# A change to a kernel

A Trainium2 kernel in raw Bass. Each change is traced through the code before it is run; then its result is given, and at the end why.

## The inputs

From the reference program:

~~~python
D_MODEL = 1024
BATCH = 1
SEQ = 1024
DEPTH = 1
MEM_LEN = 256
C_CONV = D_MODEL
CONV_WIDTH = 31
SB_HEADS = 16
SB_HEAD_DIM = D_MODEL // SB_HEADS
D_ATT = SB_HEADS * SB_HEAD_DIM
N_BRANCHES = 2
D_IN = 2 * C_CONV + 3 * D_ATT + N_BRANCHES * D_MODEL
Q_BLOCK = 128
XA_HEADS = 4
XA_HEAD_DIM = D_MODEL // XA_HEADS
PEER_HEADS = 8
PEER_KEYS = 128
PEER_EXPERTS = PEER_KEYS * PEER_KEYS
PEER_QDIM = 256
PEER_HALF = PEER_QDIM // 2
PEER_TOPK = 16
TOK_BLOCK = 128
EPS = 1e-6
kernel_name = "hybrid_conv_stickbreak_peer_block"
_drawn_inputs = setup_inputs
def setup_inputs(seed: int = 0) -> dict:
    key = jax.random.key(seed)
    ks = jax.random.split(key, 26)
    def nrm(k, shape, scale):
        return jax.random.normal(k, shape, jnp.float32) * scale
    def gain(k, shape):
        return 1.0 + 0.01 * jax.random.normal(k, shape, jnp.float32)
    L = DEPTH
    return {
        "x": nrm(ks[0], (BATCH, SEQ, D_MODEL), 1.0),
        "mem": nrm(ks[1], (BATCH, MEM_LEN, D_MODEL), 1.0),
        "norm_mix_g": gain(ks[2], (L, D_MODEL)),
        "w_in": nrm(ks[3], (L, D_MODEL, D_IN), D_MODEL ** -0.5),
        "b_gate": nrm(ks[4], (L, N_BRANCHES * D_MODEL), 0.1),
        "conv_dw_w": nrm(ks[5], (L, CONV_WIDTH, C_CONV), CONV_WIDTH ** -0.5),
        "conv_dw_b": nrm(ks[6], (L, C_CONV), 0.02),
        "conv_ln_g": gain(ks[7], (L, C_CONV)),
        "conv_ln_b": nrm(ks[8], (L, C_CONV), 0.02),
        "w_conv_out": nrm(ks[9], (L, C_CONV, D_MODEL), C_CONV ** -0.5),
        "w_attn_out": nrm(ks[10], (L, D_ATT, D_MODEL), D_ATT ** -0.5),
        "w_out": nrm(ks[11], (L, D_MODEL, D_MODEL), D_MODEL ** -0.5),
        "norm_xattn_g": gain(ks[12], (L, D_MODEL)),
        "norm_mem_g": gain(ks[13], (L, D_MODEL)),
        "w_xq": nrm(ks[14], (L, D_MODEL, D_MODEL), D_MODEL ** -0.5),
        "w_xkv": nrm(ks[15], (L, D_MODEL, 2 * D_MODEL), D_MODEL ** -0.5),
        "w_xo": nrm(ks[16], (L, D_MODEL, D_MODEL), D_MODEL ** -0.5),
        "norm_ffn_g": gain(ks[17], (L, D_MODEL)),
        "w_peer_q": nrm(ks[18], (L, D_MODEL, PEER_HEADS * PEER_QDIM), D_MODEL ** -0.5),
        "peer_sub_keys": nrm(ks[19], (L, 2, PEER_KEYS, PEER_HALF), PEER_HALF ** -0.5),
        "peer_u": nrm(ks[20], (L, PEER_EXPERTS, D_MODEL), D_MODEL ** -0.5),
        "peer_v": nrm(ks[21], (L, PEER_EXPERTS, D_MODEL), PEER_HEADS ** -0.5),
        "norm_final_g": gain(ks[22], (D_MODEL,)),
    }
def setup_inputs(seed=0):
    import zlib
    import numpy as np
    out = dict(_drawn_inputs(seed))
    spreads = {}
    factors = {'norm_mix_g': 4.025,
     'conv_ln_g': 5.307,
     'conv_ln_b': 3.843,
     'norm_xattn_g': 8.0,
     'norm_mem_g': 8.0,
     'norm_ffn_g': 26.352,
     'norm_final_g': 31.792}
    for name, (base, spread) in spreads.items():
        noise = np.random.default_rng([zlib.crc32(name.encode()), seed]).standard_normal(out[name].shape)
        drawn = base * np.exp(spread * noise) if base else spread * noise
        out[name] = __import__('jax').numpy.asarray(drawn.astype(out[name].dtype))
    for name, factor in factors.items():
        out[name] = (out[name] * factor).astype(out[name].dtype)
    return out
~~~

## The kernel

This version passes the check below. Parts that the changes do not touch are left out, as marked.

~~~python
from contextlib import ExitStack
import numpy as np
import concourse.bass as bass
from concourse import mybir
P = 128
D = 1024
T = 1024
M = 256
NC = D // P
NT = T // P
H = 512
TAPS = 31
PAD = TAPS - 1
PAIRS_PER_HEAD = 6
QUERY_AT = 3
TAIL_PAIRS = 5
# ... lines 17 to 19 left out
PH = 8
# ... lines 21 to 24 left out
GATE_SCALE = 32768.0
GT = 3
HALF = (384, 256)
TD = sum(HALF)
DENSE = (slice(0, HALF[0]), slice(HALF[0], TD))
ND = NT - GT
# ... lines 31 to 33 left out
SLOTS = 8
# ... lines 35 to 53 left out
    def sem(self, name, start=0):
        self.sems.append(self.nc.alloc_semaphore(name=f"{self.tag}_{name}"))
        if start:
            self.nc.gpsimd.sem_inc(self.sems[-1], start)
        return self.sems[-1]
# ... lines 59 to 82 left out
        nc.scalar.activation(self.rstd, self.rstd, ACT.Exp, scale=-0.5).then_inc(self.rooted, 1)
# ... lines 84 to 113 left out
def three_pass(nc, out, terms, first=True, last=True):
# ... lines 115 to 122 left out
        self.raw, self.hi, self.lo = buffers
        self.loaded = [m.sem(f"w_loaded{s}", start=16 * loads) for s in range(2)]
        self.hi_made, self.lo_made = m.sem("whi_made", start=ready), m.sem("wlo_made", start=ready)
# ... lines 126 to 128 left out
    def load(self, sync, stream, n, slot, first=False):
# ... lines 130 to 142 left out
def mixer_phase(nc, carry, front, wide, weights, y_total, gates, xT, gain, wstream, w_next, conv_w, y_out, attn_out, gate_out, gate_consts):
    with Phase(nc, "mix") as m:
# ... lines 145 to 292 left out
            def body(j, par, jj, more):
                nj, npar, njj = following(j, par, jj)
                for c in range(2, more):
                    n, _, slot = chunk(nj, npar, njj, c)
                    w.load(sync, wstream, n, slot)
                if not more:
                    next_stage()
                sync.wait_ge(conv_step, TAPS * j + TAPS)
                sync.dma_start(y_out[:, ds(j, 1), :], ybuf[:, par:par + 1, :]).then_inc(y_stored[par], 16)
                if not more:
                    sync.wait_ge(logit_stored[0], 33)
                    for s in range(2):
                        sync.dma_start(gates.gate[:, s], gate_out[:, 0, s]).then_inc(gates_loaded, 16)
                    for dst, src in zip((gates.gb, gates.lng, gates.lnb), gate_consts):
                        sync.dma_start(dst[:], src).then_inc(gates_loaded, 16)
                    sync.wait_ge(next_low, 2)
                    sync.dma_start(w.raw[:, 1], w_next[3]).then_inc(next_loaded[3], 16)
                if more:
                    store_logits(nj)
                if more:
                    sync.wait_ge(o_copied, 4 * j + 4 + 1)
                    sync.dma_start(attn_out[:, ds(j, 1), :], oT[:, par:par + 1, :]).then_inc(o_stored[par], 16)
# ... lines 315 to 322 left out
        def _(pool):
# ... lines 324 to 342 left out
            def body(j, par, jj, more):
                for i in range(NCELL):
                    if masked[i]:
                        for s in range(2):
                            mask(s, sp_raw, sp, sp_done, j, i)
                    low_part(pool, nc.gpsimd, j, 0, i)
                    for g in ends[i - 1] if i else ():
                        c, h = GROUPS[g]
                        if c != "turn" and h == 1 and c + 2 < more:
                            n, _, slot = chunk(*following(j, par, jj), c + 2)
                            w.split_low(pool, n, slot)
                    if masked[i]:
                        for s in range(2):
                            mask(s, wt_raw, wt, wt_done, j, i)
                    if not more and i in NEXT_AT:
                        n = NEXT_AT.index(i)
                        pool.wait_ge(next_high, n + 1)
                        nc.gpsimd.tensor_tensor(w.lo[:, n], w.raw[:, n], w.hi[:, n].bitcast(F32), ALU.subtract).then_inc(next_low, 1)
            pairs(pool, body)
        @block.scalar
        def _(act):
# ... lines 364 to 418 left out
            def body(j, par, jj, more):
                for i in range(NCELL):
                    a, n = col0[i], NCELL * j + i
                    for s in range(2):
                        act.wait_ge(sp_done[s], n + 1)
                        act.wait_ge(sp_used[s], n + 1)
                        nc.scalar.activation(sp_hi[:, s, a:H], sp[:, s, a:H], ACT.Copy).then_inc(sp_hi_made[s], 1)
                    if more and i:
                        for g in ends[i - 1]:
                            evict(*following(j, par, jj), g, more)
                    if not more and i in ATTN_HIGH_AT:
                        k = ATTN_HIGH_AT[i]
                        act.wait_ge(a_loaded[k % 2], 16 * (k // 2 + 1))
                        nc.scalar.activation(ahi[:, k], part[:, k % 2], ACT.Copy).then_inc(ahi_made, 1)
                    if not more and i in NEXT_AT:
                        slot = NEXT_AT.index(i)
                        act.wait_ge(next_loaded[slot], 16)
                        nc.scalar.activation(w.hi[:, slot], w.raw[:, slot], ACT.Copy).then_inc(next_high, 1)
                    if not more and i and closes[i - 1]:
                        outputs(j, par, jj, cells[i - 1][0], NCELL * j + i, more)
                    if more or i < NCELL - 1:
                        log_part(n + 1, col0[(i + 1) % NCELL])
                    for s in range(2):
                        act.wait_ge(lw_done[s], n + 1 + 1)
                        act.wait_ge(pv_done[s], n + 1)
                        ins = nc.scalar.activation(wt[:, s, a:H], lw[:, s, a:H], ACT.Exp)
                        ins.then_inc(wt_raw[s] if masked[i] else wt_done[s], 1)
                    if more and i and closes[i - 1]:
                        outputs(j, par, jj, cells[i - 1][0], NCELL * j + i, more)
                outputs(j, par, jj, 1, NCELL * j + NCELL, more)
# ... lines 449 to 463 left out
        def _(dve):
# ... lines 465 to 488 left out
            def qk_low(j, par, g):
# ... lines 490 to 492 left out
                high, low = ((q_hi, q_lo), (k_hi, k_lo))[c - 2]
# ... lines 494 to 536 left out
            def body(j, par, jj, more):
# ... lines 538 to 578 left out
        def _(pe):
            pe.wait_ge(const_made, 6)
            squares.sum(nc, pe, ones)
            def first_chunks():
# ... lines 583 to 586 left out
                for k in range(NC + 2):
                    for n, kk in ((0, k), (1, k - 2)):
# ... lines 589 to 591 left out
                        for h in range(2):
                            hs = slice(h * H, h * H + H)
                            mm = three_pass(nc, (gemm, zps)[n][:, h], [(w.hi[:, n, kk], w.lo[:, n, kk], hhi[:, kk, hs], hlo[:, kk, hs])],
                                            first=(kk == 0), last=(kk == NC - 1))
                            if kk == NC - 1:
                                mm.then_inc(group_done, 1)
            def project(j, par, jj, u):
# ... lines 599 to 610 left out
                n, _, slot = chunk(j, par, jj, c)
# ... lines 612 to 614 left out
                for k in range(k0, k0 + NC // 2):
                    mm = three_pass(nc, gemm[:, h], [(w.hi[:, slot, k], w.lo[:, slot, k], hhi[:, k, hs], hlo[:, k, hs])],
                                    first=(k == 0), last=(k == NC - 1))
# ... lines 618 to 660 left out
            def begin(n, k):
# ... lines 662 to 666 left out
                for h in range(2):
                    hs = slice(h * H, h * H + H)
                    three_pass(nc, carry[:, 2 * n + h], [(w.hi[:, n, k], w.lo[:, n, k], ahi[:, k, hs], alo[:, k, hs])],
                               first=(k == 0), last=False)
# ... lines 671 to 676 left out
            def body(j, par, jj, more):
                for i in range(NCELL):
                    for s in range(2):
                        if i < NCELL - 1:
                            z_cell(j, par, s, i + 1)
                        elif more:
                            z_cell(j + 1, 1 - par, s, 0)
                    for s in range(2):
                        add_own(j, s, i)
                    if more:
                        for u in halves(2 * i):
                            project(*following(j, par, jj), u)
                    if not more and i in BEGIN_AT:
                        begin(0, BEGIN_AT[i])
                    if not more and i == NCELL - 1:
                        begin(1, 0)
                    for s in range(2):
                        add_rest(j, s, i)
                    if more:
                        for u in halves(2 * i + 1):
                            project(*following(j, par, jj), u)
                    for s in range(2):
                        weigh(j, par, s, i, more)
                if not more:
                    for k in range(1, NC - 1):
                        begin(1, k)
# ... lines 703 to 713 left out
        self.hi, self.lo = [m.at(f"mem_{part}", [P, NC, M], F32R, at + 8192 * i) for i, part in enumerate(("hi", "lo"))]
# ... lines 715 to 718 left out
def merge_phase(nc, carry, front, wide, weights, y_total, gates, memory, xT, y_in, gate_in, wstream, half_out, x_out,
                memT, mem_gain, x_gain, w_next):
    with Phase(nc, "merge") as m:
# ... lines 722 to 750 left out
        product = m.sem("product")
# ... lines 752 to 769 left out
        def _(sync):
# ... lines 771 to 819 left out
        def _(pool):
            nc.gpsimd.memset(ones[:], 1.0).then_inc(ones_made, 1)
            pairs(pool, lambda n, i, s: w.split_low(pool, n, s), 1, NC + 1)
            def next_split_low(i):
                raw, high, low = next_w[i]
# ... lines 825 to 834 left out
        def _(pe):
            def chunk(n, s, xhi, xlo, made=None, between=None, k0=0):
                w.ready(pe, n)
                for h in range(2):
                    pe.wait_ge(bank_read, n * 2 + (h + 1))
                    hs = slice(h * H, h * H + H)
                    for k in range(k0, NC):
                        if made and h == 0:
                            pe.wait_ge(made, k + 1)
                        mm = three_pass(nc, banks[:, 2 * s + h], [(w.hi[:, s, k], w.lo[:, s, k], xhi[:, k, hs], xlo[:, k, hs])],
                                        first=(k == 0), last=(k == NC - 1))
# ... lines 846 to 876 left out
        def _(act):
# ... lines 878 to 915 left out
            def next_split_high(i):
                raw, high, _ = next_w[i]
# ... lines 918 to 945 left out
        def _(dve):
# ... lines 947 to 975 left out
            def scale(k0, k1):
# ... lines 977 to 979 left out
            def low(k0, k1):
                for k in range(k0, k1):
                    dve.wait_ge(zhi_made, k + 1)
                    nc.vector.tensor_tensor(zlo[:, k], xy[:, k], zhi[:, k].bitcast(F32), ALU.subtract).then_inc(zlo_made, 1)
# ... lines 984 to 1039 left out
def cross_attention_phase(nc, carry, front, wide, weights, memory, pairs, x_in, wstream, x_out, pairs_in, keysT, ffn_gain):
    with Phase(nc, "xattn") as m:
        HC = NC // XH
        MT = M // P
        S = NT // 2
        STEPS = XH * S
# ... lines 1046 to 1053 left out
        SLOTS = [(w.raw[:, 0], w.hi[:, 0], w.lo[:, 0], w.loaded[0]), (w.raw[:, 1], w.hi[:, 1], w.lo[:, 1], w.loaded[1]),
# ... lines 1055 to 1070 left out
        turned = m.ps("turned", [P, 2, MT, 2 * P])
# ... lines 1072 to 1092 left out
        def keys_high(act, n):
            raw, high, _, loaded = SLOTS[slot_of(n)]
            act.wait_ge(loaded, n // 3 * 16 + 16)
            nc.scalar.activation(high[:], raw[:], ACT.Copy).then_inc(w.hi_made, 1)
        def keys_low(eng, of, n):
            raw, high, low, _ = SLOTS[slot_of(n)]
# ... lines 1099 to 1101 left out
        def _(sync):
            sync.dma_start(x_in[:, NC - 1], xq[:, NC - 1]).then_inc(last_stored, 16)
            for n in range(4, KV + 2):
                raw, _, _, loaded = SLOTS[slot_of(n)]
# ... lines 1106 to 1127 left out
        def _(pool):
# ... lines 1129 to 1147 left out
        def _(pe):
# ... lines 1149 to 1159 left out
            for n in range(KV):
                w.ready(pe, n)
                pe.wait_ge(bank_read, n + 1)
                _, high, low, _ = SLOTS[slot_of(n)]
                for k in range(NC):
                    mm = three_pass(nc, gemm[:, n % 2, 0:M], [(high[:, k], low[:, k], mhi[:, k], mlo[:, k])],
                                    first=(k == 0), last=(k == NC - 1))
# ... lines 1167 to 1170 left out
            def project(n, slot, made=None):
                w.ready(pe, n)
                for h in range(2):
                    pe.wait_ge(bank_read, n * 2 + (h + 1 - KV))
                    hs = slice(h * H, h * H + H)
                    for k in range(NC):
                        if made and h == 0:
                            pe.wait_ge(made[0], made[1](k))
                        mm = three_pass(nc, gemm[:, h], [(w.hi[:, slot, k], w.lo[:, slot, k], hhi[:, k, hs], hlo[:, k, hs])],
                                        first=(k == 0), last=(k == NC - 1))
# ... lines 1181 to 1188 left out
            def turn(u):
# ... lines 1190 to 1230 left out
        def _(act):
# ... lines 1232 to 1234 left out
            def values(k):
                act.wait_ge(v_turned, k + 1)
                nc.scalar.activation(v[:, :, k * P:k * P + P], turned[:, k % 2, :, 0:P], ACT.Copy).then_inc(v_made, 1)
# ... lines 1238 to 1257 left out
            with act.Fori(NC, 3 * NC // 2) as i:
                for s in range(2):
                    n = i * 2 + s
                    for h in range(2):
                        act.wait_ge(group_done, n * 2 + (h + 1 - KV))
                        nc.scalar.activation(xq[:, ds(n - KV, 1), h * H:h * H + H].rearrange("p a t -> p (a t)"), gemm[:, h],
                                             ACT.Copy, scale=1.0 / 16).then_inc(bank_read, 1)
                    w.split_high(act, n + 2, i - 2, s)
            def copy_turned(u):
# ... lines 1267 to 1270 left out
                nc.scalar.activation(pT[:, :, 2 * s * P:2 * s * P + 2 * P], turned[:, u % 2], ACT.Copy).then_inc(pT_made, 1)
# ... lines 1272 to 1297 left out
            for k in range(NC):
# ... lines 1299 to 1304 left out
                if k == 1:
                    for g in range(4):
                        act.wait_ge(pair_loaded[g // 2], 16)
                        nc.scalar.activation(pairs.hi[:, g], pairs.raw[:, g], ACT.Copy).then_inc(pair_high, 1)
        @block.vector
        def _(dve):
# ... lines 1311 to 1315 left out
            def h_low(k):
                dve.wait_ge(hhi_made, k + 1)
                nc.vector.tensor_tensor(hlo[:, k], xq[:, k], hhi[:, k].bitcast(F32), ALU.subtract).then_inc(hlo_made, 1)
# ... lines 1319 to 1364 left out
            def sum_square(i):
# ... lines 1366 to 1369 left out
                nc.vector.tensor_tensor(x_total[:, hs], x_total[:, hs], sq[:, i % 2, 0:H], ALU.add).then_inc(x_summed, 1)
            for k in range(NC):
                for h in range(2):
                    x = xq[:, k, h * H:h * H + H]
                    dve.wait_ge(group_done, (3 * NC + k) * 2 + (h + 1 - KV))
                    nc.vector.tensor_tensor(x, x, gemm[:, h], ALU.add).then_inc(bank_read, 1)
# ... lines 1376 to 1378 left out
class PairBuffers:
    SIZE = 43 * 1024
    def __init__(self, m, at):
        KB = 1024
        self.at = at
        self.raw_low, self.raw = [m.at(name, [P, 4, D], dt, at + 48 * KB) for name, dt in (("raw_low", F32R), ("raw", F32))]
        self.hi = m.at("pair_hi", [P, 4, D], F32R, at + 64 * KB)
# ... lines 1386 to 1388 left out
class Picks:
    def __init__(self, m, at, front_at):
# ... lines 1391 to 1395 left out
        self.rows = [m.at(f"rows{t}", [P, PH * TOPK], U32, at + (5632, 7680, 34304)[t]) for t in range(GT)]
        kept_at = front_at + 16 * TD
        self.coef = m.at("coef", [P, GT, PH * TOPK], F32, kept_at)
        self.row = m.at("row", [P, GT, PH * TOPK], U32, kept_at + GT * PH * TOPK * 4)
        self.small_at = at + 101888
class TileProducts:
    def __init__(self, m, nc, pairs, h_hi, h_lo, out, pairs_in):
        self.nc, self.out, self.pairs_in = nc, out, pairs_in
        self.h_hi, self.h_lo = h_hi, h_lo
        m.sb("tiles", [P, 12 * 1024])
        assert (nc.sbuf_base + 31) // 32 * 32 == pairs.at + 48 * 1024
        m.sb("pairs", [P, pairs.SIZE // 4])
# ... lines 1408 to 1414 stand in the diff
    def dense(self, c):
        return self.out[:, c, 0:TD]
    def load(self, sync, x):
        sync.wait_ge(self.done, 2 * x - 6)
        sync.dma_start(self.raw[:, x % 4], self.pairs_in[x // 2, :, x % 2].rearrange("p c n -> p (c n)")
                       ).then_inc(self.loaded[x % 4], 16)
    def high(self, act, x, turn, s):
# ... lines 1422 to 1431 stand in the diff
        return (self.hi[:, s, kp], self.raw_low[:, s, kp], self.h_hi[:, b, k % 4, 0:width], self.h_lo[:, b, k % 4, 0:width])
    def first_pair(self, pe, made):
        for k in range(NC):
            pe.wait_ge(made, k + 1)
            for c in range(4):
# ... lines 1437 to 1445 stand in the diff
        mm.then_inc(self.done, 1)
    def take(self, act, n, x, c, h, kind):
        act.wait_ge(self.done, x * 2 + (h + 1))
        if h == 0:
            act.wait_ge(self.freed[c], n * 16 + 1)
        if kind is None:
            self.nc.scalar.activation(self.out[:, c, DENSE[h]], self.ps[:, 2 * c + h, 0:HALF[h]], ACT.Gelu_apprx_tanh
                                      ).then_inc(self.read, 1)
        else:
            self.nc.scalar.activation(self.out[:, c, h * H:h * H + H], self.ps[:, 2 * c + h], ACT.Copy).then_inc(self.read, 1)
def pair_kinds():
    kinds = [0]
    for hd in range(PH):
        for i in range(PAIRS_PER_HEAD):
            kinds.append(hd + 1 if i == QUERY_AT and hd < PH - 1 else None)
    return kinds + [None] * TAIL_PAIRS
def select_phase(nc, h_hi, h_lo, front, pairs, tiles, picks, tail_stored, x_out, pairs_in, a_out, x2t, u_stream, u_rows):
    with Phase(nc, "select") as m:
        K = TOPK
        KINDS = pair_kinds()
        N = len(KINDS)
# ... lines 1467 to 1473 left out
        res = front[:, 6144:9216].rearrange("p (r t h k) -> p r t h k", r=3, t=NT, h=PH)
# ... lines 1475 to 1477 left out
        pr = TileProducts(m, nc, pairs, h_hi, h_lo, out, pairs_in)
# ... lines 1479 to 1499 left out
        turned = scps[:].rearrange("p c (b x) n -> p (c b) (x n)", b=2)
# ... lines 1501 to 1529 left out
        PICKS = GT * K
        def heads(eng, body):
            body(0, True, False)
            with eng.Fori(1, PH - 1) as hd:
                body(hd, False, False)
            body(PH - 1, False, True)
        def pair_of(hd, i):
            return hd * PAIRS_PER_HEAD + (1 + i)
        def tile_of(hd, j):
            return hd * (2 * PAIRS_PER_HEAD) + (2 + j), hd * (PAIRS_PER_HEAD // 2) + (2 + j) // 4, (2 + j) % 4
        def kind_of(i, last):
            return 0 if i == QUERY_AT and not last else None
        @block.sync
        def _(sync):
            sync.dma_start(x_out[:, NC - 1], xT[:, NC - 1]).then_inc(x_stored, 16)
            u = 0
            for n, kind in enumerate(KINDS):
                for c in range(2):
                    x = 2 * n + c
                    if x + 4 < 2 * N:
                        pr.load(sync, x + 4)
# ... lines 1551 to 1553 left out
                    if n == N - 2 and c == 0:
                        sync.dma_start(tiles.raw[0][:], u_stream[0]).then_inc(ahead_loaded[0], 16)
                    if kind is None:
                        sync.wait_ge(pr.read, 2 * x + 2)
                        sync.dma_start(a_out[u], pr.dense(c)).then_inc(pr.freed[c] if n < N - 1 else tail_stored, 16)
                        u += 1
            sync.wait_ge(dotted, SLOTS + PH * PICKS)
            sync.dma_start(tiles.raw[1][:], u_stream[1]).then_inc(ahead_loaded[1], 16)
            for c in range(2):
                sync.wait_ge(pr.freed[c], 16 * (N - 1) + 1)
# ... lines 1564 to 1566 left out
        def _(pool):
            nc.gpsimd.iota(iota16[:], pattern=[[1, K]], base=0, channel_multiplier=0,
                           allow_small_or_imprecise_dtypes=True).then_inc(made, 1)
            nc.gpsimd.iota(fifteen[:].rearrange("p t k -> p (t k)"), pattern=[[0, NT * K]], base=K - 1, channel_multiplier=0).then_inc(made, 1)
            pool.wait_ge(x2t_stored, 16)
            def fetch(hd, k):
                t, j, s = k % GT, k // GT, k % SLOTS
                if k == 0:
                    pool.wait_ge(rows_made, hd * (2 * GT) + 2 * GT)
                pool.wait_ge(dotted, hd * PICKS + (k + 1))
# ... lines 1577 to 1589 stand in the diff
        @block.tensor
        def _(pe):
            for h in range(2):
                nc.tensor.matmul(pr.ps[:, h], ones[:], x_total[:, h * H:h * H + H], start=True, stop=True).then_inc(sum_done, 1)
            def cross(g, turned_sem, copied):
                if g >= 2:
                    pe.wait_ge(copied, g - 1)
                for k in range(NC):
# ... lines 1598 to 1603 left out
            pr.first_pair(pe, hlo_made)
# ... lines 1605 to 1607 left out
            def scores(n, hd):
                if isinstance(hd, int) and hd == 0:
# ... lines 1610 to 1612 left out
                for c in range(2):
                    pe.wait_ge(pr.read, n * 4 + (2 * c + 2))
                    for t in range(NT):
                        mm = nc.tensor.matmul(scps[:, c, t], out[:, c, TILE_AT[t]:TILE_AT[t] + P], keys[:, c], start=True, stop=True)
                    mm.then_inc(pr.freed[c], 16)
            def turn(g):
                r, b = g // 2, g % 2
                if g >= 4:
                    pe.wait_ge(high_read, g - 3)
                for x in range(HALF[b] // P):
                    mm = nc.tensor.transpose(turned[:, g % 4, x * P:x * P + P],
                                             res[:, r, HALF[0] // P * b + x].rearrange("p h k -> p (h k)"), ident[:])
# ... lines 1625 to 1634 stand in the diff
                            scores(pair_of(hd, QUERY_AT), hd + 1)
            heads(pe, body)
# ... lines 1637 to 1643 stand in the diff
                    for g in range(4):
                        turn(g)
                if j == 4:
                    pe.wait_ge(gate_made, PH + 1)
                    for g in range(4, 6):
                        turn(g)
        @block.scalar
        def _(act):
# ... lines 1652 to 1662 left out
            def tile(n, x, c, kind, following=None):
                for h in range(2):
                    pr.take(act, n, x, c, h, kind)
                if following:
                    pr.high(act, *following)
# ... lines 1668 to 1672 left out
            def copy_scores(hd):
                for c in range(2):
                    act.wait_ge(pr.freed[c], hd * (16 * PAIRS_PER_HEAD) + ((16 * (QUERY_AT + 1 - PAIRS_PER_HEAD)) + 17)
                                if not (isinstance(hd, int) and hd == 0) else 17)
# ... lines 1677 to 1681 left out
            def body(hd, first, last):
                for j in range(2 * PAIRS_PER_HEAD):
                    i = j // 2
                    x = tile_of(hd, j)[0]
                    if j == 0 and first:
                        copy_scores(0)
                    if j == 1 and not first:
                        exponent(hd - 1)
                    if j == 2 * QUERY_AT + 2 and not last:
                        copy_scores(hd + 1)
                    tile(pair_of(hd, i), x, j % 2, kind_of(i, last), tile_of(hd, j + 4))
            heads(act, body)
            def turned_high(g):
                r, b = g // 2, g % 2
                act.wait_ge(turn_done, g + 1)
                nc.scalar.activation(parts[:, r, DENSE[b]], turned[:, g % 4, 0:HALF[b]].unsqueeze(2).to_broadcast([P, HALF[b], 2]), ACT.Copy,
                                     scale=(1.0, 1.0, GATE_SCALE)[r]).then_inc(high_read, 1)
# ... lines 1699 to 1710 left out
            act.wait_ge(kept, PH)
            nc.scalar.activation(dots_of[:], dots_of[:], ACT.Gelu_apprx_tanh).then_inc(bent, 1)
            for i in range(2):
                act.wait_ge(ahead_loaded[i], 16)
                nc.scalar.activation(tiles.hi[i][:], tiles.raw[i][:], ACT.Copy).then_inc(tile_high, 1)
# ... lines 1716 to 1719 left out
        def _(dve):
# ... lines 1721 to 1728 left out
            def h_low(k):
                dve.wait_ge(hhi_made, k + 1)
                b = k // 4 * 2
                tt(h_lo[:, b:b + 2, k % 4], xT[:, k].rearrange("p (n t) -> p n t", n=2), h_hi[:, b:b + 2, k % 4].bitcast(F32),
                   ALU.subtract).then_inc(hlo_made, 1)
# ... lines 1734 to 1745 left out
            def gates(hd):
                dve.wait_ge(exp_made, hd + 1)
                nc.vector.tensor_reduce(total[:], expv[:], AX.X, ALU.add).then_inc(gate_step, 1)
# ... lines 1749 to 1766 left out
            def candidates():
                for at, row, rows, width in SECTIONS:
                    tt(cand[:, :, at:at + rows * width].rearrange("p t (a b) -> p t a b", b=width),
                       top[:, 0, :, row:row + rows].unsqueeze(3).to_broadcast([P, NT, rows, width]),
                       top[:, 1, :, 0:width].unsqueeze(2).to_broadcast([P, NT, rows, width]), ALU.add).then_inc(cand_made, 1)
# ... lines 1772 to 1784 left out
            def positions(hd):
                tt(shifted[:], best[:], best[:, :, 0:1].to_broadcast([P, NT, K]), ALU.subtract).then_inc(shift_made, 1)
# ... lines 1787 to 1796 left out
                nc.vector.tensor_scalar(rowf[:, 0], rowf[:, 0], -17.0, 0.0, ALU.add, ALU.max).then_inc(partf_made, 1)
# ... lines 1798 to 1817 left out
            def hits_halve(hd):
                dve.wait_ge(hit_step, hd * 4 + 2)
                tt(halved, hit[:, :, :, 0:8], hit[:, :, :, 8:16], ALU.add).then_inc(hit_step, 1)
            def hits_quarter(hd):
                dve.wait_ge(hit_step, hd * 4 + 3)
                tt(quartered, halved[:, :, :, 0:4], halved[:, :, :, 4:8], ALU.add).then_inc(hit_step, 1)
            def hits_sum(hd):
                dve.wait_ge(hit_step, hd * 4 + 4)
                nc.vector.tensor_reduce(res[:, 0:2, :, ds(hd, 1), :].rearrange("p r t a k -> p r t (a k)"),
                                        quartered.rearrange("p (r t) a b -> p r t a b", r=2), AX.X, ALU.add).then_inc(hit_summed, 1)
            def rows(hd):
                dve.wait_ge(hit_summed, hd + 2)
                for t in range(GT):
                    one, two = [res[:, c, ND + t, ds(hd, 1), :].rearrange("p a k -> p (a k)") for c in range(2)]
                    for dst in (row_now[:, t], picks.rows[t][:, ds(hd * K, K)]):
                        nc.vector.scalar_tensor_tensor(out=dst, in0=one, scalar=float(KEYS), in1=two, op0=ALU.mult, op1=ALU.add
                                                       ).then_inc(rows_made, 1)
            def dots(hd, a, b):
                for k in range(a, b):
                    t, j, s = k % GT, k // GT, k % SLOTS
                    dve.wait_ge(row_loaded[s], hd * (16 * PICKS // SLOTS) + (16 * (k // SLOTS) + 16))
                    nc.vector.scalar_tensor_tensor(out=picks.slots[s][:], in0=picks.slots[s][:], scalar=1.0, in1=picks.h[:, t],
                                                   op0=ALU.mult, op1=ALU.mult, accum_out=dot_now[:, t, j:j + 1]).then_inc(dotted, 1)
            def keep(hd):
                dve.wait_ge(dotted, hd * PICKS + (PICKS + SLOTS))
                nc.vector.tensor_copy(dots_of[:, :, ds(hd * K, K)], dot_now[:]).then_inc(kept, 1)
            def body(hd, first, last):
# ... lines 1845 to 1917 stand in the diff
                hs = DENSE[b]
# ... lines 1919 to 1929 stand in the diff
            turned_low(4)
            turned_low(5)
            dots(PH - 1, 8 * TAIL_PAIRS, PICKS)
            keep(PH - 1)
            dve.wait_ge(bent, 1)
            dve.wait_ge(gate_made, PH + 1)
            for t in range(GT):
                tt(picks.coef[:, t], dots_of[:, t], res[:, 2, ND + t].rearrange("p h k -> p (h k)"), ALU.mult).then_inc(coef_made, 1)
                nc.vector.tensor_copy(picks.row[:, t], picks.rows[t][:]).then_inc(coef_made, 1)
class FirstTiles:
    ROOM = 35 * 1024
    def __init__(self, m, at):
# ... lines 1942 to 1944 left out
        self.raw = [m.at(f"uraw{i}", [P, NC, P], F32, place) for i, place in enumerate(places)]
        self.hi = [m.at(f"uhi{i}", [P, NC, P], F32R, at + 16384 + 4096 * i) for i in range(2)]
class Experts1:
    def __init__(self, nc, m, tiles, h_hi, h_lo, u_stream, a_out, ps):
        self.nc, self.h_hi, self.h_lo, self.u_stream, self.a_out = nc, h_hi, h_lo, u_stream, a_out
        self.lo, self.raw, self.hi = tiles.lo, tiles.raw, tiles.hi
        self.out = [m.at(f"ugelu{i}", [P, HALF[0]], F32, tiles.at + (4096, 6144, 32768)[i]) for i in range(3)]
        self.ps = ps
        self.loaded = [m.sem(f"u_loaded{s}", start=16 if s < 2 else 0) for s in range(3)]
        self.hi_made, self.lo_made = m.sem("uhi_made", start=2), m.sem("ulo_made", start=1)
# ... lines 1955 to 1961 left out
    def store(self, sync, tile0, n, h):
        sync.wait_ge(self.gelu, 2 * n + h + 1)
        s = (2 * n + h) % 3
        sync.dma_start(self.a_out[tile0 + n, :, DENSE[h]], self.out[s][:, 0:HALF[h]]).then_inc(self.stored[s], 16)
    def split_high(self, act, n):
# ... lines 1967 to 1969 left out
        self.nc.scalar.activation(self.hi[n % 2][:], self.raw[n % 3][:], ACT.Copy).then_inc(self.hi_made, 1)
    def split_low(self, pool, n):
        pool.wait_ge(self.hi_made, n + 1)
        self.nc.gpsimd.tensor_tensor(self.lo[n % 3][:], self.raw[n % 3][:], self.hi[n % 2][:].bitcast(F32), ALU.subtract
                                     ).then_inc(self.lo_made, 1)
    def product(self, pe, n, h):
        pe.wait_ge(self.lo_made, n + 1)
        if n:
            pe.wait_ge(self.gelu, 2 * n + h - 1)
        mm = three_pass(self.nc, self.ps[:, h, 0:HALF[h]], [(self.hi[n % 2][:, k], self.lo[n % 3][:, k],
                                                             self.h_hi[:, k // 4 * 2 + h, k % 4, 0:HALF[h]],
                                                             self.h_lo[:, k // 4 * 2 + h, k % 4, 0:HALF[h]]) for k in range(NC)])
        mm.then_inc(self.done, 1)
    def activate(self, act, n, h):
        act.wait_ge(self.done, 2 * n + h + 1)
        s, before = (2 * n + h) % 3, (2 * n + h) // 3
        if before:
            act.wait_ge(self.stored[s], 16 * before)
        self.nc.scalar.activation(self.out[s][:, 0:HALF[h]], self.ps[:, h, 0:HALF[h]], ACT.Gelu_apprx_tanh).then_inc(self.gelu, 1)
def spread_value_phase(nc, h_hi, h_lo, tiles, picks, tail_stored, h_hi_at, front, front_at, u_stream, a_out, g_out, x_in, v_stream, final_gain, out,
                       v_rows, x2t, gain_rows, picked_out):
    with Phase(nc, "spread") as m:
        B = 16
        NB = B // 4
        STEPS = P // B
        N = ND * STEPS
# ... lines 1996 to 2005 left out
        m.sb("first", [P, tiles.ROOM // 4])
# ... lines 2007 to 2015 left out
        E = 4
        NG = KEYS // E
        NQ = 4
        QC = NC // NQ
# ... lines 2020 to 2036 left out
        def product_of(k, h):
            q, turn = k // QC, k % QC
# ... lines 2039 to 2076 left out
        def order(tt, half, step):
            first, between, rest = halves(tt)
# ... lines 2079 to 2087 left out
        def groups(eng, body, last, first=True):
# ... lines 2089 to 2112 left out
        def _(sync):
# ... lines 2114 to 2124 left out
            def beside(half):
                if half == -1:
                    sync.wait_ge(gated, 2 * N)
                    sync.wait_ge(one1_made, N)
                    sync.wait_ge(g_done, N * NB)
# ... lines 2130 to 2182 left out
        def _(pool):
# ... lines 2184 to 2189 left out
            def fetch(g, par, s):
                if s == 0:
                    pool.wait_ge(listed, g * 2 + 2)
                pool.wait_ge(picked, g * SV + (s + 1 + GT))
                pool.sem_inc(slot_held, 1)
                t, j = s % GT, s // GT
                nc.gpsimd.indirect_dma_start(v_slots[s][:], None, v_rows, bass.IndirectOffsetOnAxis(row_of[:, par, t, j:j + 1], 0)
                                             ).then_inc(row_loaded[s], 16)
            def body(g, par):
                opening = isinstance(g, int) and g == 0
                if opening:
                    pool.wait_ge(stored, 16 * NS * ND)
                    pool.wait_ge(ex.done, 2 * TILES)
                    pool.wait_ge(vhi_made, 3)
                    for s in range(3):
                        pool.wait_ge(ex.stored[s], 16 * (2 * TILES // 3))
                for s in range(SV):
                    fetch(g, par, s)
            groups(pool, body, body)
        @block.vector
        def _(dve):
# ... lines 2211 to 2218 left out
            for n in range(N):
# ... lines 2220 to 2225 left out
                high, low = pairwise(gate[b][:, 0]), pairwise(gate[b][:, 1])
# ... lines 2227 to 2239 left out
            def add(g, w):
# ... lines 2241 to 2253 left out
            def low(g, q):
                dve.wait_ge(vhi_made, g * NQ + (q + 1))
                split_low(nc.vector, vlo[q][:], vraw[:, q], vhi[:, q]).then_inc(vlo_made, 1)
# ... lines 2257 to 2261 left out
            def body(g, par, following=True):
                for w in range(SG):
                    if isinstance(g, int) and g == 0 and w % QG == 1:
                        dve.wait_ge(x_loaded[w // QG], 32)
                    if w % 2:
                        add(g, w)
                    for s in range(PICKED[w], PICKED[w + 1]):
                        weigh_pick(g, par, s)
                    if following and w % 3 == 0 and w // 3 < E:
                        weigh(g + 1, 1 - par, w // 3)
                    if following and w % 3 == 2 and w // 3 < E:
                        split(g + 1, 1 - par, w // 3)
                    if w == 4:
                        low(g, 3)
                    if following and w in LOWS:
                        low(g + 1, LOWS.index(w))
# ... lines 2278 to 2340 left out
        def _(pe):
# ... lines 2342 to 2357 left out
            def body(g, par):
                opening = isinstance(g, int) and g == 0
                for w in range(SG):
                    q, d, h = w // QG, w % 2, w // 2 % 2
                    if w % QG == 0:
                        pe.wait_ge(vhi_made, g * NQ + (q + 1))
                        pe.wait_ge(vlo_made, g * NQ + (q + 1))
                    if d:
                        pe.wait_ge(added, g * AG + (2 * q + h + 1))
                    hs, dp = token_half[h], slice(d * P, d * P + P)
                    for e in range(E):
                        if w == 0:
                            pe.wait_ge(ahi_made, g * E + (e + 1))
                            pe.wait_ge(alo_made, g * E + (e + 1))
                        mm = three_pass(nc, product_of(q * QC + d, h),
                                        [(vhi[:, q, e, dp], vlo[q][:, e, dp], ahi[par][:, e, hs], alo[par][:, e, hs])],
                                        first=(e == 0 and (d == 1 or (opening and (h == 0 or q % 2 == 0)))), last=(d == 1 and e == E - 1))
                    mm.then_inc(o_done, 1)
# ... lines 2376 to 2378 left out
            def last(g, par):
                for w in range(SG):
# ... lines 2381 to 2388 left out
                    for e in range(E):
# ... lines 2390 to 2392 left out
                        mm = three_pass(nc, product_of(k, h), [(vhi[:, q, e, dp], vlo[q][:, e, dp], ahi[par][:, e, token_half[h]],
                                                                alo[par][:, e, token_half[h]])],
                                        first=(d == 1 and e == 0), last=(e == E - 1 and (d == 1 or h == 0 or q % 2 == 1)))
# ... lines 2396 to 2402 left out
        def _(act_eng):
# ... lines 2404 to 2449 left out
            def body(g, par):
                list_picks(g, par)
                for e in range(E):
                    weighted_high(g, par, e)
                    if e > 0:
                        values(g, e - 1)
                values(g, NQ - 1)
# ... lines 2457 to 2478 left out
def build(nc, a, out, picked_out):
# ... lines 2480 to 2485 left out
    with ExitStack() as tensors:
# ... lines 2487 to 2503 left out
        h_hi, h_lo = [tensors.enter_context(nc.sbuf_tensor(name, [P, 4, 4, H], F32R)) for name in ("h_hi", "h_lo")]
# ... lines 2505 to 2563 left out
~~~

## The check

Each version is built for the chip and then run in the instruction-level simulator with its race detector on. The run must end, and the outputs must be finite and agree with the reference within bounds. A version can fail by a data race, a semaphore race, a deadlock, NaN or inf, wrong values, a read of memory that it has not written, or a refusal by the build. The simulator fills memory that was never written with NaN and refuses most reads of bytes that still belong to an earlier tile. The race detector takes semaphore waits and drains, with what follows from them, as order. Queue order serves between TensorE's matmuls and transposes, except in the row-tile case below; on another engine it does not order a compute instruction's write after an earlier compute instruction's read, whatever the distance. It also counts as data races, when nothing orders them, two engines on one PSUM bank and 32-partition quadrant, reads included; two matmuls from different row tiles of one tiling mode into one bank and quadrant; and two Pool instructions in which different Q7 cores both read or both write the same 16 partitions, the cores being counted from each operand's start partition. A wait on an engine's compute instruction covers its earlier compute instructions. Most reads of SBUF or PSUM bytes last written under another tensor's name are refused, padding included.

## Change 1, to the kernel above

~~~diff
--- before.py
+++ after.py
@@ -1408,7 +1408,8 @@
         self.raw_low, self.raw, self.hi = pairs.raw_low, pairs.raw, pairs.hi
         self.ps = m.ps("products", [P, 4, H])
         self.loaded = [m.sem(f"tile_loaded{s}", start=16) for s in range(4)]
-        self.hi_made, self.lo_made = m.sem("tile_hi_made", start=4), m.sem("tile_lo_made", start=4)
+        self.hi_made, self.turned = m.sem("tile_hi_made", start=4), m.sem("tile_turned", start=4)
+        self.low_loaded = [m.sem(f"tile_low_loaded{s}") for s in range(4)]
         self.done = m.sem("product_done")
         self.read = m.sem("product_read")
         self.freed = [m.sem(f"out_freed{c}", start=1) for c in range(2)]
@@ -1422,10 +1423,12 @@
         act.wait_ge(self.loaded[s], turn * 16 + 16)
         act.wait_ge(self.done, x * 2 - 6)
         self.nc.scalar.activation(self.hi[:, s], self.raw[:, s], ACT.Copy).then_inc(self.hi_made, 1)
-    def low(self, dve, x, s):
-        dve.wait_ge(self.hi_made, x + 1)
-        self.nc.vector.tensor_tensor(self.raw_low[:, s], self.raw[:, s], self.hi[:, s].bitcast(F32), ALU.subtract
-                                     ).then_inc(self.lo_made, 1)
+        act.wait_ge(self.hi_made, x + 1)
+        self.nc.scalar.activation(self.raw_low[:, s], self.hi[:, s].bitcast(F32), ACT.Copy, scale=-1.0).then_inc(self.turned, 1)
+    def low(self, pool, x):
+        pool.wait_ge(self.turned, x + 1)
+        self.nc.gpsimd.dma_start(self.raw_low[:, x % 4], self.pairs_in[x // 2, :, x % 2].rearrange("p c n -> p (c n)").bitcast(F32R),
+                                 accum_op=ALU.add).then_inc(self.low_loaded[x % 4], 16)
     def term(self, s, h, k, width):
         kp = slice(k * P, k * P + P)
         b = k // 4 * 2 + h
@@ -1437,9 +1440,9 @@
                 mm = three_pass(self.nc, self.ps[:, c], [self.term(c // 2, c % 2, k, H)], first=(k == 0), last=(k == NC - 1))
                 if k == NC - 1:
                     mm.then_inc(self.done, 1)
-    def product(self, pe, x, s, h, width):
-        if h == 0:
-            pe.wait_ge(self.lo_made, x + 1)
+    def product(self, pe, x, turn, s, h, width):
+        if h == 0 and not (isinstance(x, int) and x < 4):
+            pe.wait_ge(self.low_loaded[s], turn * 16)
         pe.wait_ge(self.read, x * 2 + (h - 3))
         bank = 2 * (s % 2) + h
         mm = three_pass(self.nc, self.ps[:, bank, 0:width], [self.term(s, h, k, width) for k in range(NC)])
@@ -1577,13 +1580,20 @@
                 pool.sem_inc(slot_held, 1)
                 nc.gpsimd.indirect_dma_start(picks.slots[s][:], None, u_rows,
                                              bass.IndirectOffsetOnAxis(row_now[:, t, j:j + 1], 0)).then_inc(row_loaded[s], 16)
+            FETCHED = (0, 8, 12, 16, 20, 24, 28, 32, 36, 40, 44, 48, 48)
             def body(hd, first, last):
-                if not first:
-                    for k in range(PICKS):
-                        fetch(hd - 1, k)
-            heads(pool, body)
-            for k in range(PICKS):
-                fetch(PH - 1, k)
+                for j in range(2 * PAIRS_PER_HEAD):
+                    if not first or j >= 2:
+                        pr.low(pool, tile_of(hd, j)[0])
+                    if not first:
+                        for k in range(FETCHED[j], FETCHED[j + 1]):
+                            fetch(hd - 1, k)
+            for hd in range(PH):
+                body(hd, hd == 0, hd == PH - 1)
+            for j in range(2 * TAIL_PAIRS):
+                pr.low(pool, 2 * (N - TAIL_PAIRS) + j)
+                for k in range(5 * j, min(5 * j + 5, PICKS)):
+                    fetch(PH - 1, k)
             pool.wait_ge(tile_high, 1)
             nc.gpsimd.tensor_tensor(tiles.lo[0][:], tiles.raw[0][:], tiles.hi[0][:].bitcast(F32), ALU.subtract
                                     ).then_inc(tile_low, 1)
@@ -1625,10 +1635,10 @@
                 mm.then_inc(turn_done, 1)
             def body(hd, first, last):
                 for j in range(2 * PAIRS_PER_HEAD):
-                    x, _, s = tile_of(hd, j)
+                    x, turn_of, s = tile_of(hd, j)
                     i = j // 2
                     for h in range(2):
-                        pr.product(pe, x, s, h, HALF[h] if kind_of(i, last) is None else H)
+                        pr.product(pe, x, turn_of, s, h, HALF[h] if kind_of(i, last) is None else H)
                         if h == 0 and j == 0 and first:
                             scores(0, 0)
                         if h == 0 and j == 2 * QUERY_AT + 2 and not last:
@@ -1637,7 +1647,7 @@
             for j in range(2 * TAIL_PAIRS):
                 x = 2 * (N - TAIL_PAIRS) + j
                 for h in range(2):
-                    pr.product(pe, x, x % 4, h, HALF[h])
+                    pr.product(pe, x, x // 4, x % 4, h, HALF[h])
                 if j == 2:
                     pe.wait_ge(sc_made, 2 * PH)
                     pe.wait_ge(hit_summed, PH + 1)
@@ -1845,73 +1855,58 @@
                 def some(a, b):
                     if not first:
                         dots(hd - 1, a, b)
-                def low(j):
-                    if not first or j >= 2:
-                        x, _, s = tile_of(hd, j)
-                        pr.low(dve, x, s)
                 alone(dve, sc_made, hd * 2 + 2)
                 first_best(0, 16)
                 alone(dve, first8, hd * NU + NU)
                 find_and_cut(0, 8)
                 some(0, 3)
-                low(0)
                 find_and_cut(8, 16)
                 alone(dve, cut8, hd * NU + NU)
                 some(3, 6)
-                low(1)
                 second_best(0, 16)
                 some(6, 9)
                 alone(dve, last8, hd * NU + NU)
                 find_second(0, 8)
                 some(9, 12)
-                low(2)
                 find_second(8, 16)
                 dve.wait_ge(index8, hd * NU + NU)
                 alone(dve, index16, hd * NU + NU + 1)
                 some(12, 15)
-                low(3)
                 candidates()
                 some(15, 18)
                 nc.vector.tensor_copy(idxf[:], idx[:]).then_inc(idxf_made, 1)
                 alone(dve, cand_made, hd * len(SECTIONS) + len(SECTIONS))
                 some(18, 21)
-                low(4)
                 candidate_best(0, 8)
                 some(21, 24)
                 alone(dve, cfirst8, hd * NT + NT)
                 candidate_cut(0, 4)
                 some(24, 27)
-                low(5)
                 candidate_cut(4, 8)
                 some(27, 30)
-                low(6)
                 if not first:
                     gates(hd - 1)
                 alone(dve, ccut8, hd * NT + NT)
                 candidate_second(0, 8)
                 some(30, 33)
-                low(7)
                 alone(dve, clast8, hd * NT + NT)
                 candidate_find(0, 8)
                 some(33, 36)
-                low(8)
                 positions(hd)
                 hits(hd)
                 some(36, 39)
                 hits_index(hd)
                 some(39, 42)
-                low(9)
                 hits_halve(hd)
                 some(42, 45)
-                low(10)
                 hits_quarter(hd)
                 some(45, 48)
-                low(11)
                 hits_sum(hd)
                 if not first:
                     keep(hd - 1)
                 rows(hd)
-            heads(dve, body)
+            for hd in range(PH):
+                body(hd, hd == 0, hd == PH - 1)
             def turned_low(g):
                 b = g % 2
                 dve.wait_ge(high_read, g + 1)
@@ -1919,11 +1914,7 @@
                 nc.vector.scalar_tensor_tensor(out=parts[:, 3, hs], in0=turned[:, g % 4, 0:HALF[b]].unsqueeze(2).to_broadcast([P, HALF[b], 2]),
                                                scalar=GATE_SCALE, in1=parts[:, 2, hs], op0=ALU.mult, op1=ALU.subtract
                                                ).then_inc(low_read, 1)
-            def tail_low(j):
-                x = 2 * (N - TAIL_PAIRS) + j
-                pr.low(dve, x, x % 4)
             for j in range(2 * TAIL_PAIRS):
-                tail_low(j)
                 dots(PH - 1, 4 * j, 4 * j + 4)
                 if j == 1:
                     gates(PH - 1)
~~~

### Trace

**1. Diff by hunk.**
- TileProducts: `lo_made` goes; `turned` (start 4) and four `low_loaded` (start 0) arrive.
- `high`: a second activation writes −hi into `raw_low[:, s]`. `low` becomes a Pool accumulate DMA from `pairs_in`.
- `product`: takes `turn`; from x = 4 it waits on `low_loaded[s]`.
- Pool: lows interleaved with `fetch` by `FETCHED`, head loop unrolled, tail 5 fetches per tile.
- PE: passes `turn_of` or `x // 4`.
- DVE: all `low` and `tail_low` calls removed, head loop unrolled.

**2. Arithmetic of the low part.** `raw_low` and `raw` share the bytes at `at + 48 * KB`. ACT writes hi from raw, waits `hi_made >= x + 1` (start 4, so 5 for x = 4, its own increment), then overwrites all 1024 columns with −hi. The DMA adds the DRAM copy, giving raw − hi. −hi is already a float32r value, so that write loses nothing. Could the source be rounded to float32r first, cancelling to zero? The Trainium skill's DMA page says that a float32r source is read as float32 and that a float32r destination casts, on the GpSimd queue only. `nc.gpsimd.dma_start` is that queue, and accumulation belongs to it too. The operands are both [128, 1024].

**3. Names.** PE and the accumulate read `raw_low`, last written as `raw_low` by ACT or the DMA. ACT reads `raw` after a `raw` load. Tiles 0 to 3 keep their earlier low parts. No name is crossed.

**4. Slot reuse.** Tile 4, slot 0: sync waits `done >= 2`, loads, `loaded[0]` = 32. ACT waits 32 and `done >= 2`, so PE has finished tile 0's hi and low. Pool waits `turned >= 5`, and the DMA adds 16 to `low_loaded[0]`. PE, with turn 1, waits 16. Tile 8 loads after `done >= 10`, which follows PE's wait on tile 4's accumulate. Each `low_loaded` has one DMA in flight. `product` no longer waits on DVE, but `low_loaded` follows `turned`, which follows hi.

**5. Counts.** `tile_of(hd, j)` gives x = 12hd + 2 + j and turn 3hd + (2 + j)//4, which is x // 4. Head 0, j = 0 and 1 are x = 2 and 3: no wait, no low. Head 3, j = 5: x = 43, turn 10, slot 3; lows 7, 11, ..., 43 make ten, 160, matched. Last: N = 1 + 48 + 5 = 54, the tail covers 98 to 107, and head 7 ends at 97. x = 107: turn 26, slot 3, 26 lows.

**6. Does Pool's order deadlock inside the heads?** `FETCHED` covers 48 over j = 0..10. `fetch(hd-1, k)` waits for `dotted`, whose final wait shows a start of 8, so it needs dot k − 8. Before the low at j = 8, k runs to 35, needing dot 27, in DVE `some(27, 30)`, ahead of `gates(hd - 1)`. Dot 27 itself needs fetch 27, issued at j = 5. Fetch 0 needs `rows(hd-1)`, at the end of the previous DVE body; that needs all 48 fetches of hd − 2, issued in the previous Pool body, and the exponent at ACT j = 1, whose lows are already issued. `copy_scores(hd + 1)` at j = 8 depends on PE j = 8, whose low asks only for dot 27. Lows at j = 9 and 10 need ACT only at j = 5 and 6. No cycle appears.

**7. Tail.** Low 98 + j follows fetch 5j − 1, needing dot 5j − 9. For j = 9 that is dot 36, the first of DVE iteration 9; for j = 5, dot 16 in iteration 4. The removed `tail_low(j)` also stood after iterations up to j − 1. DVE iteration 1 needs fetch 7, issued in Pool's j = 1. Low 98 precedes the wait for `rows(7)`, which needs head 6's 48 fetches, all issued. PE's turns at j = 2 and 4 stand behind lows 100 and 102, whose fetch demands reach dots 1 and 11. No printed wait closes a loop.

**8. `x2t_stored`.** Pool now waits for it before low 4. The store is among left-out lines. If it needed tile 4 or later it would hang; PE's crossing definition stands before `first_pair`, which suggests early work, but the deciding lines are unseen.

**9. Orders that went with `lo_made`.** PE's product at j = 8 formerly followed DVE `low(8)`, hence every read of the head's scores, before ACT's `copy_scores(hd + 1)` overwrote them. For hd ≥ 1 the order returns: fetch 35 makes Pool wait for dot 27, which lies after `find_second`, and PE waits on the DMA issued after it. For hd = 0 there are no fetches, so Pool supplies none. Is there an explicit wait? The end of `copy_scores` is left out. `alone(dve, index16, hd * NU + NU + 1)` shows `index16` starting at 1, consistent with someone waiting for the previous head through hd * NU + 1; that is suggestive only. This remains the weak point.

**10. Other DVE overwrites.** `row_now` is rewritten after `keep`, which waits for all 48 dots and thus their row loads. `expv` for the next head is written after `shift_made`, which DVE raises after the earlier `gates`. `shifted` is rewritten after `gates`, which waits `exp_made`. PE's `scps` write follows `pr.read`, later on ACT than the earlier score copy. Each is closed without `hi_made`.

**11. Late memory.** The `tiles.raw[0]` load at n = 52 follows tile 103's reads. Its low stands after fetch 24, needing dot 16 of tail iteration 4, past all of DVE's head 7 and `gates(PH - 1)`. The old order reached iteration 4 as well.

**12. Weighing.** No fault is certain in the printed lines. The riskiest new access is the accumulate into `raw_low`; it is closed by `pool.wait_ge(self.turned, x + 1)` before and `pe.wait_ge(self.low_loaded[s], turn * 16)` after. The leading danger is a race on the scores at head 0 to 1, then a hang on `x2t_stored`. A pass is forecast with moderate confidence.

Verdict before the run: it passes the check (chance of passing: 62 in 100).

### Result

The version passed the check. It also gave the right result on a Trainium2 chip.

## Why change 1 passed

A near version deadlocked:

~~~text
DeadlockException: Deadlock detected!
simulate(): machine quiescent with 5 timeline(s) still parked — deadlock:
  Core 0: ACT waits for SP, SP waits for PE, PE waits for PL, PL waits for ACT.
  The program has branches, so an instruction said to be still to come may never run.
  Core 0: ACT is stuck at I-16984 (EventSemaphore, just before kernel.py:1688): select_out_freed0 (Sem113) is 1 and must be >= 17. SP I-11664 (DMACopy, kernel.py:1561) would add 16, but comes 1 instruction after I-11662, where SP is stuck; 47 more instructions would add to it.
[cut]
~~~

From that version to this one:

~~~diff
--- before.py
+++ after.py
@@ -1442,6 +1442,6 @@
                     mm.then_inc(self.done, 1)
     def product(self, pe, x, turn, s, h, width):
-        if h == 0:
-            pe.wait_ge(self.low_loaded[s], turn * 16 + (16 if s >= 2 else 0))
+        if h == 0 and not (isinstance(x, int) and x < 4):
+            pe.wait_ge(self.low_loaded[s], turn * 16)
         pe.wait_ge(self.read, x * 2 + (h - 3))
         bank = 2 * (s % 2) + h
~~~

The easiest break was PE's wait in `product` for tiles that have no accumulate. Tiles 2 and 3 are multiplied in head 0, but Pool skips them by `if not first or j >= 2:`, so no DMA raises `low_loaded` for them; slot 2 first gains 16 from tile 6.

The near version waited for `turn * 16 + (16 if s >= 2 else 0)`. Tile 2 (turn 0, slot 2) then needs 16, which only tile 6 gives. Tile 6's `high` needs `done >= 6`, that is, tile 2 finished.

The message fits: PE waits for PL, PL for ACT. ACT's wait of `select_out_freed0` for 17 from 1 is likely `copy_scores(0)`, since `scores(0, 0)` follows PE's product of tile 2, h = 0. SP waits for PE.

`if h == 0 and not (isinstance(x, int) and x < 4):` removes the wait, and `turn * 16` equals 16 for each accumulate issued for the slot up to that tile: tile 6 waits 16, and tile 107, turn 26, has 26 lows in slot 3. The rule, from the code: a wait may ask only for increments whose producer does not need that wait to pass.

The trace in hindsight. The forecast was right. Steps 4 and 5 decided it: tiles 2 and 3 have "no wait, no low", and slot 3's counts 160 at tile 43 and 26 lows at tile 107 recount correctly. 

Step 8's "which suggests early work" was a guess about `x2t_stored`, whose lines are left out; the completed run shows no hang there. Step 9 left the scores of head 0 to 1 open because the end of `copy_scores` and `alone` are left out; the race detector reported no race. Step 12 named the accumulate's two waits, of which the second is the line the near version had wrong.

To carry over. When a semaphore that started preloaded is replaced by per-slot DMA counts, list the first tiles that have no DMA and check that each consumer's wait equals 16 times the number of DMAs issued for that slot up to that tile.
